# A change to a kernel

A Trainium2 kernel in Tile. Each change is traced through the code before it is run; then its result is given, and at the end why.

## The inputs

From the reference program:

~~~python
D_MODEL = 1024
BATCH = 1
SEQ = 512
DEPTH = 2
CHUNK = 64
N_META = 16
Q_BLOCK = 128
PAD = Q_BLOCK - N_META
N_A_LAYERS = DEPTH // 2
N_B_LAYERS = DEPTH - N_A_LAYERS
RMS_EPS = 1e-6
GN_EPS = 1e-5
ROPE_THETA = 10000.0
MASK_VALUE = -1e30
RET_HEADS = 4
RET_QK_DIM = D_MODEL // RET_HEADS
RET_V_DIM = 2 * D_MODEL // RET_HEADS
RET_IN = 2 * RET_HEADS * RET_QK_DIM + 2 * RET_HEADS * RET_V_DIM
MLA_HEADS = 8
MLA_NOPE = 128
MLA_ROPE = 64
MLA_V = 128
MLA_Q_RANK = 768
MLA_KV_RANK = 512
FFN_HIDDEN = ((8 * D_MODEL + 3 * 256 - 1) // (3 * 256)) * 256
kernel_name = "yoco_retention_mla_meta_chunk_causal_trunk"
_drawn_inputs = setup_inputs
def setup_inputs(seed: int = 0) -> dict:
    key = jax.random.key(seed)
    ks = jax.random.split(key, 24)
    f32 = jnp.float32
    res = (2 * DEPTH) ** -0.5
    def w(k, shape, fan_in, scale=1.0):
        return jax.random.normal(k, shape, f32) * (fan_in ** -0.5) * scale
    def gain(k, shape):
        return 1.0 + 0.02 * jax.random.normal(k, shape, f32)
    return {
        "x": jax.random.normal(ks[0], (BATCH, SEQ, D_MODEL), f32),
        "meta": jax.random.normal(ks[1], (N_META, D_MODEL), f32),
        "norm_mix_g": gain(ks[2], (DEPTH, D_MODEL)),
        "norm_ffn_g": gain(ks[3], (DEPTH, D_MODEL)),
        "ret_w_in": w(ks[4], (N_A_LAYERS, D_MODEL, RET_IN), D_MODEL),
        "ret_gn_g": gain(ks[5], (N_A_LAYERS, RET_HEADS * RET_V_DIM)),
        "ret_w_o": w(ks[6], (N_A_LAYERS, RET_HEADS * RET_V_DIM, D_MODEL), RET_HEADS * RET_V_DIM, res),
        "mla_norm_kv_g": gain(ks[7], (D_MODEL,)),
        "mla_w_kv_a": w(ks[8], (D_MODEL, MLA_KV_RANK + MLA_ROPE), D_MODEL),
        "mla_kv_a_norm_g": gain(ks[9], (MLA_KV_RANK,)),
        "mla_w_kv_b": w(ks[10], (MLA_KV_RANK, MLA_HEADS * (MLA_NOPE + MLA_V)), MLA_KV_RANK),
        "mla_w_q_a": w(ks[11], (N_B_LAYERS, D_MODEL, MLA_Q_RANK), D_MODEL),
        "mla_q_a_norm_g": gain(ks[12], (N_B_LAYERS, MLA_Q_RANK)),
        "mla_w_q_b": w(ks[13], (N_B_LAYERS, MLA_Q_RANK, MLA_HEADS * (MLA_NOPE + MLA_ROPE)), MLA_Q_RANK),
        "mla_w_o": w(ks[14], (N_B_LAYERS, MLA_HEADS * MLA_V, D_MODEL), MLA_HEADS * MLA_V, res),
        "ffn_w1": w(ks[15], (DEPTH, D_MODEL, FFN_HIDDEN), D_MODEL),
        "ffn_w3": w(ks[16], (DEPTH, D_MODEL, FFN_HIDDEN), D_MODEL),
        "ffn_w2": w(ks[17], (DEPTH, FFN_HIDDEN, D_MODEL), FFN_HIDDEN, res),
        "final_g": gain(ks[18], (D_MODEL,)),
    }
def setup_inputs(seed=0):
    import zlib
    import numpy as np
    out = dict(_drawn_inputs(seed))
    spreads = {}
    factors = {'norm_mix_g': 4.311,
     'norm_ffn_g': 5.255,
     'ret_gn_g': 8.0,
     'mla_norm_kv_g': 8.0,
     'mla_kv_a_norm_g': 8.0,
     'mla_q_a_norm_g': 8.0,
     'final_g': 2.907}
    for name, (base, spread) in spreads.items():
        noise = np.random.default_rng([zlib.crc32(name.encode()), seed]).standard_normal(out[name].shape)
        drawn = base * np.exp(spread * noise) if base else spread * noise
        out[name] = __import__('jax').numpy.asarray(drawn.astype(out[name].dtype))
    for name, factor in factors.items():
        out[name] = (out[name] * factor).astype(out[name].dtype)
    return out
~~~

## The kernel

This version passes the check below. Parts that the changes do not touch are left out, as marked.

~~~python
from contextlib import ExitStack
from functools import partial
import numpy as np
import concourse.bacc as bacc
import concourse.bass as bass
import concourse.tile as tile
from concourse import mybir
from concourse.bass_utils import run_bass_kernel_spmd
F32 = mybir.dt.float32
F32R = mybir.dt.float32r
BF16 = mybir.dt.bfloat16
AF = mybir.ActivationFunctionType
ALU = mybir.AluOpType
AX = mybir.AxisListType
PSUM = bass.MemoryType.PSUM
P = 128
D = 1024
KD = D // P
SEQ = 512
META = 16
T = SEQ + META
HT = T // 2
CHUNK = 64
RH = 4
RDV = 512
MH = 8
NOPE = 128
ROPE = 64
QRANK = 768
KVRANK = 512
HID = 2816
KH = HID // P
XOFF = 144
TW = XOFF + SEQ
RMS_EPS = 1e-6
GN_EPS = 1e-5
MASK = -1e30
WC = 1024
SLOTS = 61
GAINS = {"mix0": (0, 8), "ffn0": (8, 8), "kv": (16, 8), "mix1": (24, 8), "ffn1": (32, 8),
         "final": (40, 8), "kva": (48, 4), "qa": (52, 6), "gn": (58, 16)}
NG = 74
def drain(steps):
    for _ in steps:
        pass
class Filler:
    def __init__(self, work):
        self.work = work
    def step(self):
        while self.work:
            first = next(iter(self.work))
            try:
                return next(self.work[first])
            except StopIteration:
                del self.work[first]
    def until(self, name):
        while name in self.work:
            first = next(iter(self.work))
            drain(self.work.pop(first))
class Head:
    def __init__(self, k, kn, v, vi, qn, qr, krh, krl):
        self.k, self.nc = k, k.nc
        self.kn, self.v, self.vi, self.qn, self.qr, self.krh, self.krl = kn, v, vi, qn, qr, krh, krl
        self.p = [None] * 4
    def scores(self, i):
        nc = self.nc
        scale = (NOPE + ROPE) ** -0.5
        kn, qn = self.kn, self.qn
        qs = slice(i * P, (i + 1) * P)
        nk = META + P * (i + 1)
        ps = self.k.ps()
        spans = [(0, max(nk, 256))] if nk <= 512 else [(0, HT), (HT, HT)]
        for b, (c0, w) in enumerate(spans):
            out = ps[:, b * 512 : b * 512 + w]
            cs = slice(c0, c0 + w)
            terms = [(qn[0], kn[0]), (qn[0], kn[1]), (qn[1], kn[0]), (self.qr, self.krh), (self.qr, self.krl)]
            m0 = nk - CHUNK - c0
            masked = 0 <= m0 < w
            for t, (x, y) in enumerate(terms):
                nc.tensor.matmul(out, x[:, qs], y[:, cs], start=t == 0, stop=t == 4 and not masked)
            if masked:
                nc.tensor.matmul(ps[:, b * 512 + m0 : b * 512 + m0 + CHUNK], self.k.ma, self.k.mb,
                                 start=False, stop=True)
        one = len(spans) == 1
        sv = ps[:, :nk] if one else self.k.halves(ps)
        p = self.p[i] = self.k.temp()
        pv = p[:, :nk] if one else self.k.two(p)
        mx = self.k.small.tile([P, 4], F32, tag="mx", name=self.k.name("mx"))
        nc.vector.tensor_reduce(out=mx[:, 0:1], in_=sv, op=ALU.max, axis=AX.X if one else AX.XY)
        nc.vector.tensor_scalar(out=mx[:, 1:2], in0=mx[:, 0:1], scalar1=-scale, scalar2=None, op0=ALU.mult)
        nc.scalar.activation(out=pv, in_=sv, func=AF.Exp, scale=scale, bias=mx[:, 1:2], accum_out=mx[:, 2:3])
        nc.vector.reciprocal(out=mx[:, 3:4], in_=mx[:, 2:3])
        nc.vector.tensor_scalar(out=p[:, :nk], in0=p[:, :nk], scalar1=mx[:, 3:4], scalar2=None, op0=ALU.mult)
    def weights(self, i):
        k, nc, p = self.k, self.nc, self.p[i]
        qs = slice(i * P, (i + 1) * P)
        if i == 0:
            self.ph = k.tp.tile([P, 4, SEQ], F32R, tag="pth", name=k.name("pth"), bufs=1)
            self.pl = k.tp.tile([P, 4, SEQ], F32R, tag="ptl", name=k.name("ptl"), bufs=1)
            self.mh, self.ml = (z[:META, 2:4, 0:256] for z in (self.ph, self.pl))
            for z in (self.ph, self.pl):
                nc.vector.memset(z.bitcast(F32)[:, 3, 256:384], 0.0)
        pt = k.ps()
        for j in range(i + 1):
            nc.tensor.transpose(pt[:, j * P : (j + 1) * P], p[:, META + j * P : META + (j + 1) * P], k.ident)
        nc.tensor.transpose(pt[:META, 512 : 512 + P], p[:, :META], k.ident)
        ptv = pt[:, : (i + 1) * P].rearrange("p (j q) -> p j q", q=P)
        k.split(self.ph[:, : i + 1, qs], self.pl[:, : i + 1, qs], ptv)
        qm = slice(i % 2 * P, i % 2 * P + P)
        k.split(self.mh[:, i // 2, qm], self.ml[:, i // 2, qm], pt[:META, 512 : 512 + P])
    def values(self):
        k, nc = self.k, self.nc
        po = k.ps()
        for j in range(5):
            vh, vl = (u[:, self.vi * P : (self.vi + 1) * P] for u in self.v[j])
            if j < 4:
                q0 = min(j, 2) * P
                parts = [(po[:, q0:SEQ], self.ph[:, j, q0:], self.pl[:, j, q0:])]
            else:
                parts = [(po[:, c * 256 : (c + 1) * 256], self.mh[:, c], self.ml[:, c]) for c in range(2)]
            for c, (out, ph, pl) in enumerate(parts):
                for t, (x, y) in enumerate(((vh, ph), (vh, pl), (vl, ph))):
                    nc.tensor.matmul(out, x, y, start=j == 0 and t == 0, stop=j == 4 and c == 1 and t == 2)
        hi, lo = k.slot(F32R), k.slot(F32R)
        k.split(hi[:, :SEQ], lo[:, :SEQ], po[:, :SEQ])
        return hi, lo
class Kernel:
    def __init__(self, ctx, tc, a):
        self.tc, self.nc, self.a = tc, tc.nc, a
        nc = self.nc
        self.cp = ctx.enter_context(tc.tile_pool(name="const", bufs=1))
        self.wp = ctx.enter_context(tc.tile_pool(name="wts", bufs=3))
        self.sp = ctx.enter_context(tc.tile_pool(name="acts", bufs=SLOTS))
        self.tp = ctx.enter_context(tc.tile_pool(name="temps", bufs=4))
        self.small = ctx.enter_context(tc.tile_pool(name="small", bufs=6))
        self.pp = ctx.enter_context(tc.tile_pool(name="psum", bufs=4, space=PSUM))
        self.n = 0
    def name(self, s):
        self.n += 1
        return f"{s}_{self.n}"
    def slot(self, dtype=F32):
        return self.sp.tile([P, T], dtype, tag="slot", name=self.name("s"))
    def temp(self):
        return self.tp.tile([P, T], F32, tag="tmp", name=self.name("t"))
    def ps(self):
        return self.pp.tile([P, 1024], F32, tag="ps", name=self.name("ps"))
    def const(self, shape, dtype=F32, name=None, src=None, eng=None):
        t = self.cp.tile(shape, dtype, tag=name, name=name)
        if src is not None:
            (eng or self.nc.gpsimd).dma_start(out=t, in_=src)
        return t
    @staticmethod
    def halves(ps):
        return ps.rearrange("p (h c) -> p h c", h=2)[:, :, :HT]
    @staticmethod
    def two(x):
        return x.rearrange("p (h c) -> p h c", h=2)
    def view(self, ps, full):
        return self.halves(ps) if full else ps[:, :SEQ]
    def cols(self, x, full):
        return self.two(x[:, :T]) if full else x[:, :SEQ]
    def tt(self, out, a, b, op):
        self.nc.vector.tensor_tensor(out=out, in0=a, in1=b, op=op)
    def split(self, hi, lo, src):
        self.nc.scalar.copy(out=hi, in_=src)
        self.tt(lo, src, hi.bitcast(F32), ALU.subtract)
    def split_scaled(self, hi, lo, src, scale):
        self.nc.scalar.activation(out=hi, in_=src, func=AF.Copy, scale=scale)
        self.nc.vector.scalar_tensor_tensor(
            out=lo, in0=src, scalar=scale, in1=hi.bitcast(F32), op0=ALU.mult, op1=ALU.subtract)
    def weight_tiles(self):
        return (self.wp.tile([P, WC], F32, tag="raw", name=self.name("raw")),
                self.wp.tile([P, WC], F32R, tag="whi", name=self.name("whi")),
                self.wp.tile([P, WC], F32R, tag="wlo", name=self.name("wlo")))
    def weights(self, src, n=WC):
        raw, hi, lo = self.weight_tiles()
        self.nc.sync.dma_start(out=raw[:, :n], in_=src)
        self.split(hi[:, :n], lo[:, :n], raw[:, :n])
        return hi, lo
    def mm(self, ps, w, x, first, last, full):
        mm = self.nc.tensor.matmul
        for i, (p, q) in enumerate(((0, 0), (0, 1), (1, 0))):
            s, e = first and i == 0, last and i == 2
            if full:
                for h in range(2):
                    mm(ps[:, h * 512 : h * 512 + HT], w[p], x[q][:, h * HT : (h + 1) * HT], start=s, stop=e)
            else:
                mm(ps[:, :SEQ], w[p], x[q], start=s, stop=e)
    def gemm(self, src, m0, nm, x, full, chunk_k=8, evac=None, mid=None):
        nk = len(x)
        for m in range(m0, m0 + nm):
# ... lines 192 to 202 left out
    def pair(self, x, full):
        n = T if full else SEQ
        return x[0][:, :n], x[1][:, :n]
    def square_add(self, acc, x, first):
        if first:
            self.nc.scalar.activation(out=acc, in_=x, func=AF.Square)
        else:
            t = self.temp()
            tv = t[:, : acc.shape[-1]]
            self.nc.scalar.activation(out=tv, in_=x, func=AF.Square)
            self.tt(acc, acc, tv, ALU.add)
    def colsum(self, acc, full):
        ps = self.ps()
        if full:
            for h in range(2):
                self.nc.tensor.matmul(ps[:, h * 512 : h * 512 + HT], self.ones, acc[:, h * HT : (h + 1) * HT],
                                      start=True, stop=True)
        else:
            self.nc.tensor.matmul(ps[:, :SEQ], self.ones, acc[:, :SEQ], start=True, stop=True)
        return ps
    def rstd(self, r, acc, n, eps, full):
        ps = self.colsum(acc, full)
        rv = self.cols(r, full)
        self.nc.scalar.activation(out=rv, in_=self.view(ps, full), func=AF.Sqrt, scale=1.0 / n, bias=eps)
        w = T if full else SEQ
        self.nc.vector.reciprocal(out=r[:, :w], in_=r[:, :w])
    def g(self, name, i):
        o = GAINS[name][0] + i
        return self.gains[:, o : o + 1]
    def run(self):
        nc, a = self.nc, self.a
        self.h = [self.const([P, T], name=f"h{k}") for k in range(KD)]
        self.gains = self.const([P, P], name="gains", src=a["gains"], eng=nc.sync)
        self.ones = self.const([P, P], name="ones")
        nc.vector.memset(self.ones, 1.0)
        self.eps_rms = self.const([P, 1], name="eps_rms")
        nc.vector.memset(self.eps_rms, RMS_EPS)
        self.eps_gn = self.const([P, 1], name="eps_gn")
        nc.vector.memset(self.eps_gn, GN_EPS)
        self.retention()
        self.ffn(0, True, self.prep_mla)
        self.mla()
        self.ffn(1, False, None)
    def prep(self, k, name, acc, full):
        v = self.h[k] if full else self.h[k][:, META:]
        n = T if full else SEQ
        hi, lo = self.slot(F32R), self.slot(F32R)
        self.split_scaled(hi[:, :n], lo[:, :n], v, self.g(name, k))
        if acc is not None:
            self.square_add(acc[:, :n], v, k == 0)
        return hi, lo
    def prep_ffn(self, layer, k):
        if k == 0:
            self.acc, self.x = self.slot(), []
        self.x.append(self.prep(k, f"ffn{layer}", self.acc, layer == 0))
    def prep_mla(self, k):
        if k == 0:
            self.acc, self.x, self.xq = self.slot(), [], []
        self.x.append(self.prep(k, "kv", self.acc, True))
        self.xq.append(self.prep(k, "mix1", None, False))
    def retention(self):
        nc, a = self.nc, self.a
        src = (a["w_k"][0], a["w_k"][1], a["w_q"][0])
# ... lines 266 to 298 left out
        self.xm = self.meta_tiles(x, "xm")
        r = self.slot()
        self.rstd(r, acc, D, self.eps_rms[:, 0:1], True)
        rc = self.const([P, 5], name="rc")
# ... lines 303 to 306 left out
        nc.vector.memset(rc, 1.0)
        for lo, hi, n in ((0, 4, P), (4, 5, META)):
            nc.vector.tensor_scalar(out=rc[:n, lo:hi], in0=pc[:n, lo:hi], scalar1=1.0 / D, scalar2=RMS_EPS,
                                    op0=ALU.mult, op1=ALU.add)
        nc.vector.reciprocal(out=rc, in_=rc)
        cr, sr = self.slot(), self.slot()
        self.tt(cr, ct, r, ALU.mult)
        self.tt(sr, st, r, ALU.mult)
        project = None
        for hd in range(RH):
            dec = self.tp.tile([P, TW], F32, tag="pth", name=self.name("dec"), bufs=1)
            nc.gpsimd.dma_start(out=dec, in_=a["decay"][hd])
            decm = self.tp.tile([META, T], F32, tag="ptl", name=self.name("decm"), bufs=1)
            nc.gpsimd.dma_start(out=decm, in_=a["decay_meta"][hd])
            if hd:
                pk, pq = [], []
                drain(self.gemm(a["w_k"], 2 * hd, 2, x, True, evac=lambda m, ps: pk.append(ps)))
                next(project)
                k = self.rotate(pk, ct, st)
                drain(project)
                drain(self.gemm(a["w_q"], 2 * hd, 2, x, True, evac=lambda m, ps: pq.append(ps)))
                values = self.ret_values(hd, x)
                next(values)
            q = self.rotate(pq, cr, sr)
            v = next(values)
            sc = self.ret_scores(q, k, dec, decm, rc)
            drain(values)
            o = self.ret_out(sc, v)
            gate = []
            def silu_gate(m, ps):
                t = self.temp()
                self.tt(self.two(t), self.halves(ps), self.two(r), ALU.mult)
                s = self.slot()
                nc.scalar.activation(out=s, in_=t, func=AF.Silu)
                gate.append(s)
            gates = self.gemm(a["w_g"], 4 * hd, 4, x, True, evac=silu_gate)
            y = []
            for _ in self.group_norm(hd, o, gate, y):
                next(gates, None)
            drain(gates)
            project = self.ret_project(hd, y)
        drain(project)
    def rotate(self, got, c, s):
        p1, p2 = (self.halves(p) for p in got)
        out = []
        for (u, cu), (w, cw), op in (((p1, c), (p2, s), ALU.subtract), ((p1, s), (p2, c), ALU.add)):
            m1, m2 = self.temp(), self.temp()
            self.tt(self.two(m1), u, self.two(cu), ALU.mult)
            self.tt(self.two(m2), w, self.two(cw), ALU.mult)
            self.tt(m1, m1, m2, op)
            hi, lo = self.slot(F32R), self.slot(F32R)
            self.split(hi, lo, m1)
            out.append((hi, lo))
        return out
    def meta_tiles(self, x, name):
        t = self.const([P, len(x), 48], F32R, name=name)
        self.nc.vector.memset(t.bitcast(F32), 0.0)
        for k, z in enumerate(x):
            for i in range(2):
                self.nc.scalar.copy(out=t[:, k, 32 * i : 32 * i + META], in_=z[i].bitcast(F32)[:, :META])
        return t
    def token_rows(self, x, xm, w, j, hi, lo):
        mm = self.nc.tensor.matmul
        ps = self.ps()
        last = len(x) - 1
        if j < 4:
            c = slice(META + P * j, META + P * (j + 1))
            for k in range(last + 1):
                for i, (p, q) in enumerate(((0, 0), (0, 1), (1, 0))):
                    mm(ps[:, :256], x[k][p][:, c], w[k][q], start=k == 0 and i == 0, stop=k == last and i == 2)
            self.split(hi, lo, ps[:, :256])
            return
        for k in range(last + 1):
            for i in (1, 0) if k else (0, 1):
                if i == 0:
                    mm(ps[:48, :256], xm[:, k], w[k][0], start=k == 0, stop=k == last)
                else:
                    mm(ps[:META, :256], xm[:, k, :META], w[k][1], start=False, stop=False)
        t = self.temp()[:META, :256]
        self.nc.scalar.copy(out=t, in_=ps[32:48, :256])
        self.tt(t, ps[:META, :256], t, ALU.add)
        self.split(hi, lo, t)
    def ret_values(self, hd, x):
        v = [(self.slot(F32R), self.slot(F32R)) for _ in range(5)]
        for c in range(2):
            src = self.a["w_v"][2 * hd + c]
            w = [self.weights(src[:, i * WC : (i + 1) * WC]) for i in range(2)]
            w = [[u[:, (k % 4) * 256 : (k % 4 + 1) * 256] for u in w[k // 4]] for k in range(KD)]
            if c == 0:
                yield
            for j in range(5):
                n = P if j < 4 else META
                self.token_rows(x, self.xm, w, j, *(z[:n, c * 256 : (c + 1) * 256] for z in v[j]))
            yield v
    def ret_scores(self, q, k, dec, decm, rc):
        nc = self.nc
        out = []
        for j in range(5):
            t0, n = (META + P * j, P) if j < 4 else (0, META)
            hs = (0, 1) if j in (0, 1, 4) else (1,)
            ps = self.ps()
            for half in hs:
                i = 0
                for d in range(2):
                    for p, s in ((0, 0), (0, 1), (1, 0)):
                        nc.tensor.matmul(ps[:n, half * 512 : half * 512 + HT], k[d][p][:, t0 : t0 + n],
                                         q[d][s][:, half * HT : (half + 1) * HT], start=i == 0, stop=i == 5)
                        i += 1
            c0 = hs[0] * HT
            w = T - c0
            d0 = c0 + P - P * j
            table = decm if j == 4 else dec[:, d0 : d0 + w]
            t = self.temp()
            if len(hs) == 2:
                pv, tv, dv = self.halves(ps)[:n], self.two(t)[:n], self.two(table)
            else:
                pv, tv, dv = ps[:n, 512 : 512 + HT], t[:n, :w], table
            nc.vector.scalar_tensor_tensor(out=tv, in0=pv, scalar=rc[:n, j : j + 1], in1=dv,
                                           op0=ALU.mult, op1=ALU.mult)
            if j == 3:
                hi, lo = out[2][0], out[2][1]
                off = HT
            else:
                hi, lo = self.slot(F32R), self.slot(F32R)
                off = 0
            self.split(hi[:n, off : off + w], lo[:n, off : off + w], t[:n, :w])
            out.append((hi, lo, off, hs, n))
        return out
    def ret_out(self, sc, v):
        o = []
        for vt in range(4):
            ps = self.ps()
            for half in range(2):
                js = [j for j in range(5) if half in sc[j][3]]
                for j in js:
                    hi, lo, off, hs, n = sc[j]
                    c0 = off + (half * HT if len(hs) == 2 else 0)
                    for i, (p, s) in enumerate(((0, hi), (0, lo), (1, hi))):
                        self.nc.tensor.matmul(ps[:, half * 512 : half * 512 + HT],
                                              v[j][p][:n, vt * P : (vt + 1) * P], s[:n, c0 : c0 + HT],
                                              start=j == js[0] and i == 0, stop=j == js[-1] and i == 2)
            t = self.slot()
            self.nc.scalar.copy(out=self.two(t), in_=self.halves(ps))
            o.append(t)
        return o
    def group_norm(self, hd, o, gate, y):
        nc = self.nc
        s = self.temp()
        self.tt(s, o[0], o[1], ALU.add)
        self.tt(s, s, o[2], ALU.add)
        self.tt(s, s, o[3], ALU.add)
        yield
        mu = self.halves(self.colsum(s, True))
        sq = self.temp()
        for vt in range(4):
            ov = self.two(o[vt])
            nc.vector.scalar_tensor_tensor(out=ov, in0=mu, scalar=-1.0 / RDV, in1=ov, op0=ALU.mult, op1=ALU.add)
            self.square_add(sq, o[vt], vt == 0)
        yield
        rs = self.temp()
        self.rstd(rs, sq, RDV, self.eps_gn[:, 0:1], True)
        for vt in range(4):
            while len(gate) <= vt:
                yield
            nc.vector.scalar_tensor_tensor(out=o[vt], in0=o[vt], scalar=self.g("gn", 4 * hd + vt), in1=rs,
                                           op0=ALU.mult, op1=ALU.mult)
            self.tt(o[vt], o[vt], gate[vt], ALU.mult)
            hi, lo = self.slot(F32R), self.slot(F32R)
            self.split(hi, lo, o[vt])
            y.append((hi, lo))
    def ret_project(self, hd, y):
        for mp in range(KD // 2):
            hi, lo = self.weights(self.a["w_ro"][hd, mp])
# ... lines 480 to 497 left out
        got = []
# ... lines 499 to 512 left out
        def add(m, ps):
            hv = self.two(self.h[m]) if full else self.h[m][:, META:]
            self.tt(hv, self.view(ps, full), hv, ALU.add)
            if part:
                prep(m)
# ... lines 518 to 526 left out
    def mla(self):
# ... lines 528 to 532 left out
        qtr = [self.slot(), self.slot()]
# ... lines 534 to 544 left out
        def evac_kv(m, ps):
            t = self.slot()
            self.tt(self.two(t), self.halves(ps), self.two(r), ALU.mult)
            craw.append(t)
            if m < 4:
                self.square_add(kacc, t, m == 0)
        def evac_q(m, ps):
            z = self.slot()
            self.tt(z[:, :SEQ], ps[:, :SEQ], r[:, META:], ALU.mult)
            qraw.append(z)
            self.square_add(qacc[:, :SEQ], z[:, :SEQ], m == 0)
        drain(self.gemm(a["w_kva"], 0, 5, xkv, True, evac=evac_kv,
                        mid=partial(self.rstd, r, acc, D, self.eps_rms[:, 0:1], True)))
        ckv, cq = [], []
# ... lines 559 to 568 left out
        krh, krl = self.slot(F32R), self.slot(F32R)
# ... lines 570 to 572 left out
        for _ in steps:
            next(norm, None)
        drain(norm)
        self.cm = self.meta_tiles(ckv, "cm")
        kv = [None] * (MH // 2)
        qn = [None] * MH
        qrope, att = [None, None], []
        def keys_values(pr):
            kn = []
            whi, wlo = self.weights(a["w_kbk"][pr])
            for i in range(2):
                ps = self.ps()
                for k in range(4):
                    c = slice((i * 4 + k) * P, (i * 4 + k + 1) * P)
                    self.mm(ps, (whi[:, c], wlo[:, c]), ckv[k], k == 0, k == 3, True)
                hi, lo = self.slot(F32R), self.slot(F32R)
                self.split(self.two(hi), self.two(lo), self.halves(ps))
                kn.append((hi, lo))
                yield
            v = []
            kv[pr] = kn, v
            yield from self.mla_values(pr, ckv, v)
        def query(n):
            def evac(m, ps):
                hi, lo = self.slot(F32R), self.slot(F32R)
                self.split(hi[:, :SEQ], lo[:, :SEQ], ps[:, :SEQ])
                qn[n] = hi, lo
            yield from self.gemm(a["w_qbn"], n, 1, cq, False, evac=evac)
        def rotary(g):
            got = []
            steps = self.gemm(a["w_qbr"], 2 * g, 2, cq, False, evac=lambda m, ps: got.append(ps[:, :SEQ]))
            yield next(steps)
            next(steps)
            qrope[g] = [self.slot(F32R) for _ in range(4)]
            yield from self.rotate_queries(got, qtr, qrope[g], urgent=g == 0)
        def project(pairs, g):
            w = [self.weights(a["w_mo"][pr, g]) for pr in pairs]
            for m in range(4 * g, 4 * g + 4):
                ps = self.ps()
                for i, pr in enumerate(pairs):
                    for k in range(2):
                        c = slice((m % 4 * 2 + k) * P, (m % 4 * 2 + k + 1) * P)
                        self.mm(ps, (w[i][0][:, c], w[i][1][:, c]), self.pair(att[2 * pr + k], False),
                                i == 0 and k == 0, i == len(pairs) - 1 and k == 1, False)
                hv = self.h[m][:, META:]
                self.tt(hv, ps[:, :SEQ], hv, ALU.add)
                if MH // 2 - 1 in pairs:
                    self.prep_ffn(1, m)
                yield
        first, second = keys_values(0), keys_values(1)
        next(first)
        norm = self.normed(qraw, qacc, "qa", QRANK, False, cq)
        next(norm)
        drain(first)
        for i, _ in enumerate(norm):
            if i % 2:
                next(second)
# ... lines 630 to 636 left out
        filler = Filler(order)
        prev = None
        for n in range(MH):
            pr, i = divmod(n, 2)
            filler.until(f"q{n}")
            kn, v = kv[pr]
            cur = Head(self, kn[i], v, i, qn[n], qrope[n // 4][n % 4], krh, krl)
            cur.scores(0)
            filler.step()
            if prev:
                prev.weights(3)
            filler.step()
            cur.scores(1)
            filler.step()
            if prev:
                att.append(prev.values())
            cur.scores(2)
            cur.weights(0)
            filler.step()
            cur.scores(3)
            cur.weights(1)
            filler.step()
            cur.weights(2)
            prev = cur
        prev.weights(3)
        filler.step()
        att.append(prev.values())
        filler.until("p2")
        drain(project([3], 0))
        drain(project([2, 3], 1))
    def normed(self, raw, acc, name, n, full, out):
        w = T if full else SEQ
        r = self.slot()
        self.rstd(r, acc, n, self.eps_rms[:, 0:1], full)
        yield
        for k, z in enumerate(raw):
            self.nc.vector.scalar_tensor_tensor(out=z[:, :w], in0=z[:, :w], scalar=self.g(name, k), in1=r[:, :w],
                                                op0=ALU.mult, op1=ALU.mult)
            hi, lo = self.slot(F32R), self.slot(F32R)
            self.split(hi[:, :w], lo[:, :w], z[:, :w])
            out.append((hi, lo))
            yield
    def mla_values(self, pr, ckv, out):
        w = self.weights(self.a["w_kbv"][pr])
        w = [[u[:, k * 256 : (k + 1) * 256] for u in w] for k in range(4)]
        v = [(self.slot(F32R), self.slot(F32R)) for _ in range(2)]
        vm = self.slot(F32R)
        for j in range(5):
            if j < 4:
                c = (j % 2) * 256
                out.append([u[:, c : c + 256] for u in v[j // 2]])
            else:
                out.append((vm[:META, :256], vm[:META, 256:512]))
            self.token_rows(ckv, self.cm, w, j, *out[j])
            yield
    def rotate_queries(self, got, tr, heads, urgent):
        p1, p2 = got
        c, s = (z[:, :SEQ] for z in tr)
        parts = []
        for u, w, op in ((c, s, ALU.subtract), (s, c, ALU.add)):
            m1, m2 = self.slot()[:, :SEQ], self.slot()[:, :SEQ]
            self.tt(m1, p1, u, ALU.mult)
            self.tt(m2, p2, w, ALU.mult)
            parts.append((m1, m2, op))
        for half, (m1, m2, op) in enumerate(parts):
            self.tt(m1, m1, m2, op)
            hi, lo = (self.slot(F32R)[:, :SEQ] for _ in range(2))
            self.split(hi, lo, m1)
            for j in range(4):
                to, of = half * 32, slice(32 * j, 32 * j + 32)
                if urgent:
                    self.nc.scalar.copy(out=heads[j][to : to + 32, :SEQ], in_=m1[of])
                else:
                    self.nc.gpsimd.dma_start(out=heads[j][to : to + 32, :SEQ], in_=hi[of])
                self.nc.gpsimd.dma_start(out=heads[j][64 + to : 96 + to, :SEQ], in_=lo[of])
            if half == 0:
                yield
    def finish(self, src, x):
        nc = self.nc
        n = SEQ // 2
        acc, r = self.slot(), self.slot()
        kept = {}
        def norm(half):
            tok = slice(half * n, (half + 1) * n)
            frames = slice(META + half * n, META + (half + 1) * n)
            ps = self.ps()
            nc.tensor.matmul(ps[:, :n], self.ones, acc[:, tok], start=True, stop=True)
            nc.scalar.activation(out=r[:, tok], in_=ps[:, :n], func=AF.Sqrt, scale=1.0 / D, bias=self.eps_rms[:, 0:1])
            nc.vector.reciprocal(out=r[:, tok], in_=r[:, tok])
            for k in range(KD):
                hv = self.h[k][:, frames]
                nc.vector.scalar_tensor_tensor(out=hv, in0=hv, scalar=self.g("final", k), in1=r[:, tok],
                                               op0=ALU.mult, op1=ALU.mult)
                nc.sync.dma_start(out=self.a["outT"][:, k, tok], in_=hv)
        for half in range(2):
            tok = slice(half * n, (half + 1) * n)
            frames = slice(META + half * n, META + (half + 1) * n)
            for m in range(KD):
                w = kept.get(m)
                if w is None:
                    w = []
                    for k0, k1 in ((0, 8), (8, KH // 2)):
                        raw, hi, lo = self.weight_tiles()
                        nc.sync.dma_start(out=raw[:, : (k1 - k0) * P], in_=src[m][:, k0 * P : k1 * P])
                        for k in range(k0, k1, 4):
                            c = slice((k - k0) * P, (min(k + 4, k1) - k0) * P)
                            if m > 1:
                                z = [self.slot(F32R)[:, : c.stop - c.start] for _ in range(2)]
                            else:
                                z = hi[:, c], lo[:, c]
                            self.split(z[0], z[1], raw[:, c])
                            w.append(z)
                    if m > 1:
                        kept[m] = w
                ps = self.ps()
                for k in range(len(x)):
                    hi, lo = (z[:, k % 4 * P : (k % 4 + 1) * P] for z in w[k // 4])
                    xh, xl = (z[:, tok] for z in x[k])
                    for i, (p, q) in enumerate(((hi, xh), (hi, xl), (lo, xh))):
                        nc.tensor.matmul(ps[:, :n], p, q, start=k == 0 and i == 0, stop=k == len(x) - 1 and i == 2)
                if half and m == 1:
                    norm(0)
                hv = self.h[m][:, frames]
                self.tt(hv, ps[:, :n], hv, ALU.add)
                self.square_add(acc[:, tok], hv, m == 0)
        norm(1)
def _blocks(w, cols=P):
    k, m = w.shape
    return np.ascontiguousarray(
        w.reshape(k // P, P, m // cols, cols).transpose(2, 1, 0, 3)).reshape(m // cols, P, k // P * cols)
def _angles(dim):
    inv = np.float32(1.0) / (np.float32(10000.0) ** (np.arange(0, dim, 2, dtype=np.float32) / np.float32(dim)))
    ang = np.arange(T, dtype=np.float32)[None, :] * inv.astype(np.float32)[:, None]
    return np.cos(ang).astype(np.float32), np.sin(ang).astype(np.float32)
def _constants():
    c, s = _angles(256)
# ... lines 773 to 775 left out
    qtrig = np.stack([np.tile(c[:, META:], (4, 1)), np.tile(s[:, META:], (4, 1))], 1)
# ... lines 777 to 782 left out
    mm = np.arange(META)[:, None]
# ... lines 784 to 815 left out
    qr = qb[:, :, NOPE:].reshape(QRANK, 2, 4, 2, 32).transpose(0, 1, 3, 2, 4)
# ... lines 817 to 820 left out
def kernel(**inputs):
    arrays = _arrays(inputs)
    nc = bacc.Bacc("TRN2", target_bir_lowering=False, num_devices=1)
    a = {k: nc.dram_tensor(k, v.shape, mybir.dt.from_np(v.dtype), kind="ExternalInput").ap()
         for k, v in arrays.items()}
    a["outT"] = nc.dram_tensor("outT", (P, KD, SEQ), F32, kind="ExternalOutput").ap()
    with tile.TileContext(nc) as tc:
        with ExitStack() as ctx:
            Kernel(ctx, tc, a).run()
    r = run_bass_kernel_spmd(nc, [arrays], core_ids=[0])
    out = np.asarray(r.results[0]["outT"]).transpose(1, 0, 2).reshape(D, SEQ)
    return np.ascontiguousarray(out.T)[None]
~~~

## The check

Each version is built for the chip and then run in the instruction-level simulator with its race detector on. The run must end, and the outputs must be finite and agree with the reference within bounds. A version can fail by a data race, a semaphore race, a deadlock, NaN or inf, wrong values, a read of memory that it has not written, or a refusal by the build. The simulator fills memory that was never written with NaN and refuses most reads of bytes that still belong to an earlier tile. Tile gives a tile its slot at its first write; tiles of one tag take their slots in the order in which the code first writes them, while other ready work may be reordered; a deadlock over slots is found when the kernel is built. The race detector takes semaphore waits and drains, with what follows from them, as order. Queue order serves between TensorE's matmuls and transposes, except in the row-tile case below; on another engine it does not order a compute instruction's write after an earlier compute instruction's read, whatever the distance. It also counts as data races, when nothing orders them, two engines on one PSUM bank and 32-partition quadrant, reads included; two matmuls from different row tiles of one tiling mode into one bank and quadrant; and two Pool instructions in which different Q7 cores both read or both write the same 16 partitions, the cores being counted from each operand's start partition. A wait on an engine's compute instruction covers its earlier compute instructions. Most reads of SBUF or PSUM bytes last written under another tensor's name are refused, padding included.

## Change 1, to the kernel above

~~~diff
--- before.py
+++ after.py
@@ -36,7 +36,7 @@
 GN_EPS = 1e-5
 MASK = -1e30
 WC = 1024
-SLOTS = 61
+SLOTS = 57
 GAINS = {"mix0": (0, 8), "ffn0": (8, 8), "kv": (16, 8), "mix1": (24, 8), "ffn1": (32, 8),
          "final": (40, 8), "kva": (48, 4), "qa": (52, 6), "gn": (58, 16)}
 NG = 74
@@ -58,10 +58,11 @@
             first = next(iter(self.work))
             drain(self.work.pop(first))
 class Head:
-    def __init__(self, k, kn, v, vi, qn, qr, krh, krl):
+    def __init__(self, k, n, kn, v, vi, qn, qr, krh, krl):
         self.k, self.nc = k, k.nc
         self.kn, self.v, self.vi, self.qn, self.qr, self.krh, self.krl = kn, v, vi, qn, qr, krh, krl
         self.p = [None] * 4
+        self.pm = k.meta_p[n % 2]
     def scores(self, i):
         nc = self.nc
         scale = (NOPE + ROPE) ** -0.5
@@ -97,7 +98,6 @@
         if i == 0:
             self.ph = k.tp.tile([P, 4, SEQ], F32R, tag="pth", name=k.name("pth"), bufs=1)
             self.pl = k.tp.tile([P, 4, SEQ], F32R, tag="ptl", name=k.name("ptl"), bufs=1)
-            self.mh, self.ml = (z[:META, 2:4, 0:256] for z in (self.ph, self.pl))
             for z in (self.ph, self.pl):
                 nc.vector.memset(z.bitcast(F32)[:, 3, 256:384], 0.0)
         pt = k.ps()
@@ -106,21 +106,18 @@
         nc.tensor.transpose(pt[:META, 512 : 512 + P], p[:, :META], k.ident)
         ptv = pt[:, : (i + 1) * P].rearrange("p (j q) -> p j q", q=P)
         k.split(self.ph[:, : i + 1, qs], self.pl[:, : i + 1, qs], ptv)
-        qm = slice(i % 2 * P, i % 2 * P + P)
-        k.split(self.mh[:, i // 2, qm], self.ml[:, i // 2, qm], pt[:META, 512 : 512 + P])
+        k.stacked(self.pm[:, qs], pt[:META, 512 : 512 + P], 64)
     def values(self):
         k, nc = self.k, self.nc
         po = k.ps()
-        for j in range(5):
-            vh, vl = (u[:, self.vi * P : (self.vi + 1) * P] for u in self.v[j])
-            if j < 4:
-                q0 = min(j, 2) * P
-                parts = [(po[:, q0:SEQ], self.ph[:, j, q0:], self.pl[:, j, q0:])]
-            else:
-                parts = [(po[:, c * 256 : (c + 1) * 256], self.mh[:, c], self.ml[:, c]) for c in range(2)]
-            for c, (out, ph, pl) in enumerate(parts):
-                for t, (x, y) in enumerate(((vh, ph), (vh, pl), (vl, ph))):
-                    nc.tensor.matmul(out, x, y, start=j == 0 and t == 0, stop=j == 4 and c == 1 and t == 2)
+        c = slice(self.vi * P, (self.vi + 1) * P)
+        for j in range(4):
+            vh, vl = (u[:, c] for u in self.v[j])
+            q0 = min(j, 2) * P
+            ph, pl = self.ph[:, j, q0:], self.pl[:, j, q0:]
+            for t, (x, y) in enumerate(((vh, ph), (vh, pl), (vl, ph))):
+                nc.tensor.matmul(po[:, q0:SEQ], x, y, start=j == 0 and t == 0, stop=False)
+        nc.tensor.matmul(po[:, :SEQ], self.v[4][:, c], self.pm[:, :SEQ], start=False, stop=True)
         hi, lo = k.slot(F32R), k.slot(F32R)
         k.split(hi[:, :SEQ], lo[:, :SEQ], po[:, :SEQ])
         return hi, lo
@@ -164,6 +161,11 @@
     def split(self, hi, lo, src):
         self.nc.scalar.copy(out=hi, in_=src)
         self.tt(lo, src, hi.bitcast(F32), ALU.subtract)
+    def stacked(self, dst, src, lo_at):
+        hi_at = 96 - lo_at
+        self.nc.scalar.copy(out=dst[:META], in_=src)
+        self.tt(dst[lo_at : lo_at + META], src, dst[:META].bitcast(F32), ALU.subtract)
+        self.nc.scalar.copy(out=dst[hi_at : hi_at + META], in_=src)
     def split_scaled(self, hi, lo, src, scale):
         self.nc.scalar.activation(out=hi, in_=src, func=AF.Copy, scale=scale)
         self.nc.vector.scalar_tensor_tensor(
@@ -235,6 +237,10 @@
         self.gains = self.const([P, P], name="gains", src=a["gains"], eng=nc.sync)
         self.ones = self.const([P, P], name="ones")
         nc.vector.memset(self.ones, 1.0)
+        self.meta_v = [self.const([80, RDV], F32R, name=f"meta_v{i}") for i in range(2)]
+        self.meta_p = [self.const([80, T], F32R, name=f"meta_p{i}") for i in range(2)]
+        for z in self.meta_v + self.meta_p:
+            nc.vector.memset(z.bitcast(F32), 0.0)
         self.eps_rms = self.const([P, 1], name="eps_rms")
         nc.vector.memset(self.eps_rms, RMS_EPS)
         self.eps_gn = self.const([P, 1], name="eps_gn")
@@ -329,7 +335,7 @@
                 next(values)
             q = self.rotate(pq, cr, sr)
             v = next(values)
-            sc = self.ret_scores(q, k, dec, decm, rc)
+            sc = self.ret_scores(q, k, dec, decm, rc, self.meta_p[hd % 2])
             drain(values)
             o = self.ret_out(sc, v)
             gate = []
@@ -365,7 +371,7 @@
             for i in range(2):
                 self.nc.scalar.copy(out=t[:, k, 32 * i : 32 * i + META], in_=z[i].bitcast(F32)[:, :META])
         return t
-    def token_rows(self, x, xm, w, j, hi, lo):
+    def token_rows(self, x, xm, w, j, out):
         mm = self.nc.tensor.matmul
         ps = self.ps()
         last = len(x) - 1
@@ -374,7 +380,7 @@
             for k in range(last + 1):
                 for i, (p, q) in enumerate(((0, 0), (0, 1), (1, 0))):
                     mm(ps[:, :256], x[k][p][:, c], w[k][q], start=k == 0 and i == 0, stop=k == last and i == 2)
-            self.split(hi, lo, ps[:, :256])
+            self.split(*out, ps[:, :256])
             return
         for k in range(last + 1):
             for i in (1, 0) if k else (0, 1):
@@ -385,9 +391,10 @@
         t = self.temp()[:META, :256]
         self.nc.scalar.copy(out=t, in_=ps[32:48, :256])
         self.tt(t, ps[:META, :256], t, ALU.add)
-        self.split(hi, lo, t)
+        self.stacked(out, t, 32)
     def ret_values(self, hd, x):
-        v = [(self.slot(F32R), self.slot(F32R)) for _ in range(5)]
+        v = [(self.slot(F32R), self.slot(F32R)) for _ in range(4)]
+        vm = self.meta_v[hd % 2]
         for c in range(2):
             src = self.a["w_v"][2 * hd + c]
             w = [self.weights(src[:, i * WC : (i + 1) * WC]) for i in range(2)]
@@ -395,10 +402,10 @@
             if c == 0:
                 yield
             for j in range(5):
-                n = P if j < 4 else META
-                self.token_rows(x, self.xm, w, j, *(z[:n, c * 256 : (c + 1) * 256] for z in v[j]))
-            yield v
-    def ret_scores(self, q, k, dec, decm, rc):
+                cs = slice(c * 256, (c + 1) * 256)
+                self.token_rows(x, self.xm, w, j, [z[:, cs] for z in v[j]] if j < 4 else vm[:, cs])
+            yield v, vm
+    def ret_scores(self, q, k, dec, decm, rc, sm):
         nc = self.nc
         out = []
         for j in range(5):
@@ -423,28 +430,35 @@
                 pv, tv, dv = ps[:n, 512 : 512 + HT], t[:n, :w], table
             nc.vector.scalar_tensor_tensor(out=tv, in0=pv, scalar=rc[:n, j : j + 1], in1=dv,
                                            op0=ALU.mult, op1=ALU.mult)
+            if j == 4:
+                self.stacked(sm, t[:META], 64)
+                continue
+            off = 0
             if j == 3:
                 hi, lo = out[2][0], out[2][1]
                 off = HT
             else:
                 hi, lo = self.slot(F32R), self.slot(F32R)
-                off = 0
-            self.split(hi[:n, off : off + w], lo[:n, off : off + w], t[:n, :w])
-            out.append((hi, lo, off, hs, n))
-        return out
+            self.split(hi[:, off : off + w], lo[:, off : off + w], t[:, :w])
+            out.append((hi, lo, off, hs))
+        return out, sm
     def ret_out(self, sc, v):
+        mm = self.nc.tensor.matmul
+        (sc, sm), (v, vm) = sc, v
         o = []
         for vt in range(4):
             ps = self.ps()
+            c = slice(vt * P, (vt + 1) * P)
             for half in range(2):
-                js = [j for j in range(5) if half in sc[j][3]]
-                for j in js:
-                    hi, lo, off, hs, n = sc[j]
+                out = ps[:, half * 512 : half * 512 + HT]
+                for j in range(4):
+                    hi, lo, off, hs = sc[j]
+                    if half not in hs:
+                        continue
                     c0 = off + (half * HT if len(hs) == 2 else 0)
                     for i, (p, s) in enumerate(((0, hi), (0, lo), (1, hi))):
-                        self.nc.tensor.matmul(ps[:, half * 512 : half * 512 + HT],
-                                              v[j][p][:n, vt * P : (vt + 1) * P], s[:n, c0 : c0 + HT],
-                                              start=j == js[0] and i == 0, stop=j == js[-1] and i == 2)
+                        mm(out, v[j][p][:, c], s[:, c0 : c0 + HT], start=j == 0 and i == 0, stop=False)
+                mm(out, vm[:, c], sm[:, half * HT : (half + 1) * HT], start=False, stop=True)
             t = self.slot()
             self.nc.scalar.copy(out=self.two(t), in_=self.halves(ps))
             o.append(t)
@@ -604,7 +618,7 @@
             yield next(steps)
             next(steps)
             qrope[g] = [self.slot(F32R) for _ in range(4)]
-            yield from self.rotate_queries(got, qtr, qrope[g], urgent=g == 0)
+            yield from self.rotate_queries(got, qtr, qrope[g])
         def project(pairs, g):
             w = [self.weights(a["w_mo"][pr, g]) for pr in pairs]
             for m in range(4 * g, 4 * g + 4):
@@ -640,7 +654,7 @@
             pr, i = divmod(n, 2)
             filler.until(f"q{n}")
             kn, v = kv[pr]
-            cur = Head(self, kn[i], v, i, qn[n], qrope[n // 4][n % 4], krh, krl)
+            cur = Head(self, n, kn[i], v, i, qn[n], qrope[n // 4][n % 4], krh, krl)
             cur.scores(0)
             filler.step()
             if prev:
@@ -680,16 +694,15 @@
         w = self.weights(self.a["w_kbv"][pr])
         w = [[u[:, k * 256 : (k + 1) * 256] for u in w] for k in range(4)]
         v = [(self.slot(F32R), self.slot(F32R)) for _ in range(2)]
-        vm = self.slot(F32R)
         for j in range(5):
             if j < 4:
                 c = (j % 2) * 256
                 out.append([u[:, c : c + 256] for u in v[j // 2]])
             else:
-                out.append((vm[:META, :256], vm[:META, 256:512]))
-            self.token_rows(ckv, self.cm, w, j, *out[j])
+                out.append(self.meta_v[pr // 2][:, pr % 2 * 256 : (pr % 2 + 1) * 256])
+            self.token_rows(ckv, self.cm, w, j, out[j])
             yield
-    def rotate_queries(self, got, tr, heads, urgent):
+    def rotate_queries(self, got, tr, heads):
         p1, p2 = got
         c, s = (z[:, :SEQ] for z in tr)
         parts = []
@@ -704,10 +717,7 @@
             self.split(hi, lo, m1)
             for j in range(4):
                 to, of = half * 32, slice(32 * j, 32 * j + 32)
-                if urgent:
-                    self.nc.scalar.copy(out=heads[j][to : to + 32, :SEQ], in_=m1[of])
-                else:
-                    self.nc.gpsimd.dma_start(out=heads[j][to : to + 32, :SEQ], in_=hi[of])
+                self.nc.scalar.copy(out=heads[j][to : to + 32, :SEQ], in_=m1[of])
                 self.nc.gpsimd.dma_start(out=heads[j][64 + to : 96 + to, :SEQ], in_=lo[of])
             if half == 0:
                 yield
@@ -740,13 +750,13 @@
                         nc.sync.dma_start(out=raw[:, : (k1 - k0) * P], in_=src[m][:, k0 * P : k1 * P])
                         for k in range(k0, k1, 4):
                             c = slice((k - k0) * P, (min(k + 4, k1) - k0) * P)
-                            if m > 1:
+                            if m > 2:
                                 z = [self.slot(F32R)[:, : c.stop - c.start] for _ in range(2)]
                             else:
                                 z = hi[:, c], lo[:, c]
                             self.split(z[0], z[1], raw[:, c])
                             w.append(z)
-                    if m > 1:
+                    if m > 2:
                         kept[m] = w
                 ps = self.ps()
                 for k in range(len(x)):
~~~

### Trace

1. Hunks in order.
 - `SLOTS` goes from 61 to 57 (tag "slot", 2112 bytes per partition each).
 - `Head` takes `n` and `self.pm = k.meta_p[n % 2]`. `mh`/`ml` inside "pth"/"ptl" go away.
 - `weights` writes `pm[:, qs]` by `stacked`.
 - `values` does four j terms and then one 80-row matmul.
 - `stacked` is new: rows 0, 32 and 64.
 - `run` adds `meta_v0/1` [80, 512] and `meta_p0/1` [80, 528], zeroed.
 - `token_rows`, `ret_values`, `ret_scores`, `ret_out` and `mla_values` move their meta rows into these consts.
 - `rotate_queries` always uses the ScalarE copy.
 - `finish` keeps weights only for m > 2.

2. Space. Freed: 4 × 2112 = 8448 bytes per partition. Added: 2 × 512 × 4 + 2 × 528 × 4 = 4096 + 4224 = 8320. The net is 128 bytes less; both row sizes are multiples of 32, so padding to 32 bytes adds nothing. The space is not a refusal.

3. Do the stacked rows pair correctly? For V, `stacked(out, t, 32)` gives hi at 0, lo at 32 and hi at 96−32 = 64. For P and the retention scores, `lo_at` = 64 gives hi at 0, lo at 64 and hi at 32. Row products: 0–15 vh·ph; 32–47 vl·ph; 64–79 vh·pl. These are exactly the three old terms. Rows 16–31 and 48–63 are 0 × 0, from `nc.vector.memset(z.bitcast(F32), 0.0)`, and no later write reaches them.

4. Operand rules in `stacked`. The first copy takes `src` at partition 0 into `dst[:META]`. The `tt` has in0 = src (PSUM `pt`, or SBUF `t` at partition 0) and in1 = `dst[:META]` at partition 0. There is at most one PSUM input, and two SBUF inputs start in one quadrant, so the Trainium skill's VectorE hang condition for inputs in different quadrants does not apply. The output starts at 32 or 64 with 16 partitions; the same page judges an output's start quadrant separately from the inputs' and only holds the instruction. The second copy shifts quadrants on ScalarE, as `heads[j][to : to + 32, :SEQ]` from `m1[of]` does.

5. Could the three writes race? ScalarE writes rows 0–15, VectorE reads them and writes 64–79 (or 32–47), and ScalarE writes the remaining band: no two write the same rows. The VectorE read of rows 0–15 is a cross-engine RAW on the named tile, which Tile turns into a wait. On PSUM, `pt` bank 1 is read by ScalarE, VectorE and ScalarE; Tile serializes a same-bank pair of two engines. Rewrites of `pm` two heads later wait on the PE readers by the tile's access history.

6. `values` for one head. j = 0 covers `po[:, 0:512]` with start=True at t = 0. j = 1 covers 128:512; j = 2 and 3 cover 256:512, all with start=False. Then `self.v[4][:, c]` [80, 128] and `self.pm[:, :SEQ]` [80, 512] add over all 512 columns with stop=True. By the Trainium skill's PSUM page, the first start clears the bank's bits and the later writes add. All four `qs` blocks of `pm` are written: `prev.weights(3)` precedes `prev.values()` both in the loop and at the end. Is a cell of `ph` now unwritten? j = 3 reads 256:512, where 256:384 is the memset and 384:512 comes from `weights(3)`; j = 2 reads 256:512, from `weights(2)` and `weights(3)`. The removed mh/ml area, j 2–3 columns 0–255, is read by nobody.

7. Row tiles: the new matmul has K = 80 from partition 0, beside K = 128 from partition 0. Both begin in row group 0, so there are no two different row positions in one bank.

8. `ret_out`. `(sc, sm), (v, vm) = sc, v` evaluates its right side first. `ret_scores` returns four entries plus `sm`; j = 3 still uses `out[2]` with `off = HT`. Half 0 uses j = 0 and 1 (hs (0,1)) plus meta; half 1 uses j = 0..3 plus meta. j = 0 is in both, so `start=j == 0 and i == 0` fires once per bank. `sm` is filled over 528 columns: at j = 4, hs = (0, 1), w = 528 and `t[:META]` is whole. `vm` gets columns 0:256 at c = 0 and 256:512 at c = 1, and `drain(values)` runs before `ret_out`. `yield v, vm` reaches `v = next(values)` as a tuple.

9. Consts shared across phases. Retention uses `meta_v[hd % 2]`; MLA pairs 0 and 1 use the halves of `meta_v0`, pairs 2 and 3 those of `meta_v1`. All four live pairs have distinct columns. Heads read `[:, pr % 2 * 256 ...]` and then `c`, within 256. `meta_p` columns 512–527 are not read in MLA.

10. `rotate_queries` for g = 1: `heads[j]` rows 0–31 and 32–63 come from `m1[of]` copied with F32R rounding, the value `hi` held. Rows 64–127 still come by DMA from `lo`. Every row is written. `hi` loses its DMA readers and frees earlier; `m1` is held a little longer.

11. Slots in `finish`. Three chunks per m, two slots each: m = 3..7 gives 30. `acc` and `r` make 32; 11 hidden pairs (22 slots) make 54. That is under 57; the old rule would give 60 and stick, so the `m > 2` change is needed and sufficient. In the second half, m = 2 reloads through "whi"/"wlo", whose two tiles per m fit bufs=3.

12. Slots in retention: x 16, a handful of trig/r tiles, q and k 8, v 8, sc 6, giving about 43. At the end of layer 0's FFN, with 11 hidden pairs, `prep_mla` gives 22 + 1 + 16 + 16 = 55. The body of `ffn` is left out, so one or two further live slots cannot be excluded by sight; 55 fits.

13. Slots in MLA. Base: ckv 8, cq 12, krh/krl 2, qtr 2 = 24. Two pairs of keys and values now cost 16 instead of 18. Rotary peaks near 10 with heads. With one query pair the first rotary stands near 52. Later peaks depend on `order`, which is left out; the drop there is two slots with two pairs live, against four taken from the pool. This is the one place a build deadlock could sit, and the printed lines do not show one.

14. Forecast. No arithmetic, operand or ordering fault appears. The riskiest new access is the 80-row matmul over `pm`, closed by the zeroing memset and by `prev.weights(3)` before `prev.values()`. The remaining doubt is slot pressure during attention, which would appear as a deadlock at build. A pass is the likelier result.

Verdict before the run: it passes the check (chance of passing: 72 in 100).

### Result

The version passed the check.

## Why change 1 passed

A near version deadlocked:

~~~text
DeadlockException: Deadlock detected!
Tile s_2014_14614 (needed by I-14616, InstTensorCopy from kernel.py::162) is waiting for a slot of tag 'slot' of pool 'acts' (bufs=57); all of that tag's slots are held by s_1795_13480, s_1796_13481, s_1807_13552, s_1808_13553, s_1819_13624, s_1820_13625, s_1831_13696, s_1832_13697, s_1843_13768, s_1844_13769, s_1855_13840, s_1856_13841, s_1867_13912, s_1868_13913, s_1879_13984, s_1880_13985, s_1891_14056, s_1892_14057, s_1903_14128, s_1904_14129, s_1915_14200, s_1916_14201, s_1917_14204, s_1937_14312, s_1938_14313, s_1939_14316, s_1940_14317, s_1944_14324, s_1945_14325, s_1951_14370, s_1952_1 [cut]
[cut]
~~~

From that version to this one (the hunks that bear on the fault; 4 others are left out):

~~~diff
--- before.py
+++ after.py
@@ -754,5 +751,5 @@
                         for k in range(k0, k1, 4):
                             c = slice((k - k0) * P, (min(k + 4, k1) - k0) * P)
-                            if m > 1:
+                            if m > 2:
                                 z = [self.slot(F32R)[:, : c.stop - c.start] for _ in range(2)]
                             else:
@@ -760,5 +757,5 @@
                             self.split(z[0], z[1], raw[:, c])
                             w.append(z)
-                    if m > 1:
+                    if m > 2:
                         kept[m] = w
                 ps = self.ps()
~~~

The tightest place settled by the printed lines is `finish`, because `SLOTS = 57` takes four slots away. Every weight group stored in `kept` stays live until the second half reads it. One `m` has three groups of two tiles, so six slots. With `if m > 2`, `m` 3 to 7 hold 30; the 11 hidden pairs hold 22; `acc` and `r` hold 2. That is 54 of 57.

The near version differs here by `m > 1`. There `m` 2 to 7 want 36, beside 22 and `acc`: 59 in the first half, before `r` is first written. Its message fits this. Eleven pairs run from s_1795 to s_1916, s_1917 fits `acc`, and s_1937 to s_1940 with s_1944 and s_1945 are the six of `m` = 2. Each further `m` makes 14 names, so s_2014 is the first tile of the last group of `m` = 7, written by the copy in `split`. Before it 22 + 1 + 30 + 4 = 57 are held, and none can go before the second half. The deciding rule, that a slot is held until the tile's last reader, is confirmed by the message. The older kernel's 61 slots covered its total of 60.

On a chip. No chip run of this version is shown, and a pass in the simulator leaves that open.

The trace in hindsight. Step 11 decided it: 54 fits, and the old rule's total of 60 does not. The near run confirms that count; its first-half demand is 59, since `r` is first written in `norm(0)`.

Step 13 is false in "This is the one place a build deadlock could sit": step 12 already counts 55 of 57 at `prep_mla`, also beside left-out code, and `finish` reaches 54. Step 14 repeats this in naming attention alone for slot pressure.

Steps 12 and 13 rest on left-out `ffn`, `mla` and `order`; "about 43" and "near 52" are estimates. The pass settles the open slot doubts and the stacked rows for the simulator. What the near version's four left-out hunks would have done past the build is not shown.

To carry over. When a change lowers a pool's `bufs`, add up every tile kept for a later pass together with the inputs that pass still reads, and check that the keep threshold moved with the pool size.
